# Trunk of latent attention, gated FFN, linear recurrence, mixture of experts

A Trainium2 kernel in raw Bass, and a series of changes to it. Each change is traced through the code, then its result is given.

The kernel runs latent attention, a dense gated feed-forward layer, a gated linear recurrence and a routed mixture of experts over 256 tokens. Weights stream through six slots of `raw`; `split_hi` and `split_lo` turn each slot into a high and a low part, and the tensor engine multiplies them into eight PSUM banks. The per-slot semaphores `landed`, `hi_done`, `lo_done` and `used` order the load, the two splits and the last matmul that reads the slot. In the expert part, slots 0 and 1 hold the gate weights, 2 and 3 the up weights, 4 and 5 the down weights, and every step of an expert uses each slot once. The first step of an expert also runs `combine`, which multiplies the previous expert's output by `onehot_T` for `add_results` to add to `res`, and the last step gathers the tokens of the next expert.

## The inputs

The reference program's inputs, by name, type and shape:

~~~text
x: float32 [1, 256, 1024]
positions: int32 [1, 256]
norm_mix: float32 [2, 1024]
norm_ffn: float32 [2, 1024]
norm_final: float32 [1024]
mla_w_in: float32 [1, 1024, 672]
mla_q_norm: float32 [1, 384]
mla_kv_norm: float32 [1, 256]
mla_w_uq: float32 [1, 384, 1536]
mla_w_ukv: float32 [1, 256, 2048]
mla_w_o: float32 [1, 1024, 1024]
lru_w_in: float32 [1, 1024, 2048]
lru_conv_w: float32 [1, 4, 1024]
lru_conv_b: float32 [1, 1024]
lru_w_a: float32 [1, 8, 128, 128]
lru_b_a: float32 [1, 1024]
lru_w_x: float32 [1, 8, 128, 128]
lru_b_x: float32 [1, 1024]
lru_lam: float32 [1, 1024]
lru_w_out: float32 [1, 1024, 1024]
pool_w_grp: float32 [0, 4, 256, 256]
pool_scale: float32 [0, 1024]
gmlp_w_in: float32 [0, 1024, 2048]
gmlp_ln_g: float32 [0, 1024]
gmlp_ln_b: float32 [0, 1024]
gmlp_w_s: float32 [0, 4, 128, 128]
gmlp_b_s: float32 [0, 4, 128]
gmlp_w_out: float32 [0, 1024, 1024]
ffn_w_gate: float32 [1, 1024, 3584]
ffn_w_up: float32 [1, 1024, 3584]
ffn_w_down: float32 [1, 3584, 1024]
moe_w_router: float32 [1, 1024, 8]
moe_w_gate: float32 [1, 8, 1024, 3584]
moe_w_up: float32 [1, 8, 1024, 3584]
moe_w_down: float32 [1, 8, 3584, 1024]
~~~

## The kernel

This version passes the check below. Parts that the changes do not touch are left out, as marked.

~~~python
from contextlib import ExitStack
import numpy as np
import concourse.bass as bass
from concourse import mybir
F32 = mybir.dt.float32
F32R = mybir.dt.float32r
BF16 = mybir.dt.bfloat16
I32 = mybir.dt.int32
ALU = mybir.AluOpType
ACT = mybir.ActivationFunctionType
AX = mybir.AxisListType.X
P = 128
BANK = 512
BIG = 3.0e38
ROUND = 1.5 * 2.0 ** 23
RMS_EPS = 1e-6
def trunk(nc, x, positions, norm_mix, norm_ffn, norm_final, mla_w_in, mla_q_norm, mla_kv_norm,
          mla_w_uq, mla_w_ukv, mla_w_o, lru_w_in, lru_conv_w, lru_conv_b, lru_w_a, lru_b_a,
          lru_w_x, lru_b_x, lru_lam, lru_w_out, ffn_w_gate, ffn_w_up, ffn_w_down, moe_w_router,
          moe_w_gate, moe_w_up, moe_w_down, out):
    T, D = x.shape[1], x.shape[2]
    TT, KT = T // P, D // P
    QR, KVR = mla_q_norm.shape[1], mla_kv_norm.shape[1]
    LAT = mla_w_in.shape[2]
    ROPE = LAT - QR - KVR
    HALF = ROPE // 2
    HEADS, V = 16, 64
    NOPE = V
    QK = NOPE + ROPE
    SCALE = float(QK) ** -0.5
    F = ffn_w_gate.shape[2]
    E = moe_w_router.shape[2]
    STEPS = F // BANK
    SLOT_TOKENS = P
    SLOTS = 6
    UNIT = 2048
    CONV = lru_conv_w.shape[1]
    assert T == 256 and D == 1024 and F % BANK == 0 and LAT == 672
    with ExitStack() as ctx:
        def sb(stack, name, shape, dt):
            return stack.enter_context(nc.sbuf_tensor(name, shape, dt))
        def sem(name):
            return ctx.enter_context(nc.semaphore(name))
# ... lines 44 to 58 left out
        psum = ctx.enter_context(nc.psum_tensor("psum", [P, 8, BANK], F32))
# ... lines 60 to 131 left out
        Q_BANKS = [(4, 5, 6), (0, 1, 2)]
        KV_BANKS = [(3, 7, 4, 5), (6, 0, 1, 2)]
        decay = gain_lru.rearrange("p (c t) -> p c t", t=T)
        drive = x_br[:, :, CONV - 1:]
        CB, BA, LAM = 32, 40, 56
# ... lines 137 to 144 left out
        FFN_BASE = 2
        LRU_BASE = FFN_BASE + STEPS
        MOE_BASE = [LRU_BASE + (13 - s + SLOTS - 1) // SLOTS for s in range(SLOTS)]
        def mla_use(n):
            return n % SLOTS, n // SLOTS + 1
        def lru_use(n):
            return n % SLOTS, LRU_BASE + n // SLOTS + 1
# ... lines 152 to 260 left out
        def slab(w, c0, n):
            return w[:, c0:c0 + n].rearrange("(k p) f -> p k f", p=P)
        def row_tiles(w, k0, n):
            return w[k0 * P:(k0 + n) * P, :].rearrange("(k p) f -> p k f", p=P)
        W_IN, W_UQ, W_UKV, W_O = 0, 3, 6, 8
        UQ, UKV = mla_w_uq.shape[2], mla_w_ukv.shape[2]
        IN_TILES = [(0, 3), (3, 3), (6, 2)]
# ... lines 268 to 271 left out
        L_X, L_AX, L_G, L_OUT = 0, 4, 5, 9
# ... lines 273 to 282 left out
        def unit(t, s, b):
            return t[:, s, 0:UNIT // b * b].rearrange("p (a b) -> p a b", b=b)
        def load(sp, use, src):
            s, n = use
            if not isinstance(n, int) or n > 1:
                sp.wait_ge(lo_done[s], n - 1)
            a, b = src.shape[1], src.shape[2]
            dst = raw[:, s, 0:a * b].rearrange("p (a b) -> p a b", b=b)
            sp.dma_start(dst, src).then_inc(landed[s], 16)
        def split_hi(act, use, width=UNIT):
            s, n = use
            act.wait_ge(landed[s], n * 16)
            if not isinstance(n, int) or n > 1:
                act.wait_ge(used[s], n - 1)
            act.activation(w_hi[:, s, 0:width], raw[:, s, 0:width], ACT.Copy).then_inc(hi_done[s], 1)
        def split_lo(eng, use, width=UNIT):
            s, n = use
            eng.wait_ge(hi_done[s], n)
            eng.tensor_tensor(w_lo[:, s, 0:width], raw[:, s, 0:width], w_hi[:, s, 0:width].bitcast(F32),
                              ALU.subtract).then_inc(lo_done[s], 1)
        def ready(pe, use):
            s, n = use
            pe.wait_ge(lo_done[s], n)
# ... lines 306 to 324 left out
        def xT_high(act, phase, dst):
            for t in range(TT):
                for h in range(2):
                    act.wait_ge(xT_ps, 4 * phase + 2 * t + h + 1)
                    act.activation(dst[:, 4 * h:4 * h + 4, t * P:(t + 1) * P],
                                   psum[:, 2 * t + h].rearrange("p (a b) -> p a b", b=P),
                                   ACT.Copy).then_inc(xT_hi, 1)
        def xT_low(dve, phase, dst, high):
            for t in range(TT):
                for h in range(2):
                    dve.wait_ge(xT_hi, 4 * phase + 2 * t + h + 1)
                    area = (slice(None), slice(4 * h, 4 * h + 4), slice(t * P, (t + 1) * P))
                    dve.tensor_tensor(dst[area], psum[:, 2 * t + h].rearrange("p (a b) -> p a b", b=P),
                                      high[area].bitcast(F32), ALU.subtract).then_inc(xT_lo, 1)
# ... lines 339 to 363 left out
            def moe_loads(e, j, step):
                for s in range(SLOTS):
                    load(sp, (s, step + (MOE_BASE[s] + 1)), moe_v[s // 2][e, s % 2, j])
# ... lines 367 to 380 left out
        def _(pool):
            links = [0]
            def link(ins):
                links[0] += 1
                ins.then_inc(pool_link, 1)
                pool.wait_ge(pool_link, links[0])
            def gain(n, dst, src):
                pool.dma_start(dst, src.partition_broadcast(P)).then_inc(gain_in[n], 16)
            gain(0, gain_mla[:], norm_mix[0])
            for n, w in enumerate([lru_conv_w[0].rearrange("w (c p) -> (w c) p", p=P)]
                                  + [a[0].rearrange("(c p) -> c p", p=P)
                                     for a in (lru_conv_b, lru_b_a, lru_b_x, lru_lam)]):
                at = 0 if n == 0 else 24 + 8 * n
                pool.dma_start(rows[at:at + w.shape[0], :], w).then_inc(small_in, 16)
            pool.dma_start(pos_i, positions[0].rearrange("(t p) -> t p", p=P)).then_inc(small_in, 16)
# ... lines 396 to 404 left out
            def inverse_roots(at, width):
                roots[0] += 1
                pool.wait_ge(var_ready, roots[0])
                r = rstd[:, at:at + width]
                pool.tensor_tensor(r, r, half[:, 0:1].broadcast_to([P, width]), ALU.pow).then_inc(rstd_ready, 1)
            def token_roots():
                for t in range(TT):
                    inverse_roots(t, 1)
# ... lines 413 to 436 left out
            def areas(t, width):
                return [k[:, t, 0:width, NOPE + 16 * 0:NOPE + 16], k[:, t, 0:width, NOPE + 16:NOPE + 32],
                        rope_area[:, 0:width, :]]
# ... lines 440 to 486 left out
            def pool_use(s, step):
                return s, step + (MOE_BASE[s] + 1)
# ... lines 489 to 497 left out
        def _(act):
            def copy(dst, src):
                return act.activation(dst, src, ACT.Copy)
            for n in range(W_IN, W_UQ):
                split_hi(act, mla_use(n), IN_TILES[n][1] * LAT)
            xT_high(act, 0, xTh_mla)
            for n in range(W_UQ, W_UKV):
                split_hi(act, mla_use(n), UQ)
            act.wait_ge(angles, 1)
            act.activation(trig[:], red[:], ACT.Sin).then_inc(trig_ready, 1)
            for t in range(TT):
                for b, (c0, c1) in enumerate([(0, BANK), (BANK, LAT)]):
                    if t == TT - 1 and b == 1:
                        act.wait_ge(used[mla_use(W_UQ - 1)[0]], 1)
                    else:
                        act.wait_ge(lat_ps, 2 * t + b + 1)
                    copy(latent[:, t, c0:c1], psum[:, 4 + 2 * t + b, 0:c1 - c0]).then_inc(lat_ready, 1)
            for n in range(W_UKV, W_O):
                split_hi(act, mla_use(n), UKV)
            for t in range(TT):
                for b, n in enumerate([4, 1]):
# ... lines 519 to 521 left out
            for t in range(TT):
                for b in range(3):
                    if t == TT - 1 and b == 2:
                        act.wait_ge(used[mla_use(W_UKV - 1)[0]], mla_use(W_UKV - 1)[1])
                    else:
                        act.wait_ge(q_ps, 3 * t + b + 1)
                    copy(q[:, t].rearrange("p h c -> p (h c)")[:, b * BANK:(b + 1) * BANK],
                         psum[:, Q_BANKS[t][b]]).then_inc(q_copied, 1)
            for n in range(W_O, W_O + 2):
                split_hi(act, mla_use(n))
            for t in range(TT):
                for b in (0, 1):
# ... lines 534 to 538 left out
            for n in range(W_O + 2, W_O + 4):
                split_hi(act, mla_use(n))
            def qk_copy(h):
                act.wait_ge(qkT_ps, h + 1)
                copy(qkT[0:QK, h % 2, :], psum[0:QK, h % 2, :]).then_inc(qkT_ready, 1)
            def exps(h):
                act.wait_ge(max_ready, h + 1)
                b = h % 2
                for r, (c0, c1) in enumerate([(0, P), (P, 3 * P)]):
                    act.activation(probs[:, b, c0:c1], probs[:, b, c0:c1], ACT.Exp, scale=SCALE,
                                   bias=nmx[:, 2 * b + r:2 * b + r + 1],
                                   accum_out=tot[:, 2 * b + r:2 * b + r + 1]).then_inc(exp_ready, 1)
            def pT_copy(h):
                act.wait_ge(probsT_ps, h + 1)
                copy(probs_T[:, h % 2, :], psum[:, 4 + h % 2, 0:3 * P]).then_inc(probsT_ready, 1)
            def o_high(g):
                act.wait_ge(o_ps, g + 1)
                copy(xTh_mla[:, g, :], psum[:, 6 + g % 2, 0:T]).then_inc(o_hi, 1)
# ... lines 557 to 565 left out
            for s in (0, 1):
                split_hi(act, (s, FFN_BASE + 1))
            act.wait_ge(sp_in, 1)
            act.activation(sp_t[:, 0], sp_t[:, 1], ACT.Exp, scale=-1.0).then_inc(sp_exp, 1)
            xT_high(act, 1, xTh_ffn)
            for s in (2, 3):
                split_hi(act, (s, FFN_BASE + 1))
            with act.Fori(0, STEPS) as i:
                split_hi(act, (4, i + FFN_BASE + 1))
                act.wait_ge(fg_ps, i + 1)
                act.activation(hid_f[:, 0], psum[:, 0], ACT.Tanh, scale=0.5).then_inc(f_tanh, 1)
                split_hi(act, (5, i + FFN_BASE + 1))
                act.wait_ge(used[1], i + FFN_BASE + 1)
                act.activation(hid_f[:, 1], psum[:, 2], ACT.Tanh, scale=0.5).then_inc(f_tanh, 1)
                for t in range(TT):
                    act.wait_ge(fT_ps, i * TT + t + 1)
                    copy(hTh_f[:, t], psum[:, 2 * t].rearrange("p (a b) -> p a b", b=P)).then_inc(fT_hi, 1)
                    for s in (2 * t, 2 * t + 1):
                        split_hi(act, (s, i + FFN_BASE + 2))
            s_ax = lru_use(L_AX)
            act.wait_ge(wx_landed, 16)
            split_hi(act, s_ax)
            xT_high(act, 2, xTh_lru)
            split_hi(act, lru_use(L_G))
            def x_copy(c):
                s, n = lru_use(L_X + c // 2)
                if c % 2 == 0:
                    act.wait_ge(xbr_ps, c // 2 + 1)
                else:
                    act.wait_ge(used[s], n)
                copy(x_br[:, c, CONV - 1:], psum[:, c % 2, 0:T]).then_inc(xbr_copied, 1)
            def xc_high(c):
                act.wait_ge(xc_ready, c + 1)
                if c > 1:
                    act.wait_ge(ri_ps, c - 1)
                copy(xch[:, c % 2], states[:, c]).then_inc(xc_hi, 1)
            def sigmoids(c):
                if c < KT - 1:
                    act.wait_ge(ri_ps, c + 1)
                else:
                    act.wait_ge(used[s_ax[0]], s_ax[1])
                for g, dst in enumerate([decay[:, c], drive[:, c]]):
                    act.activation(dst, psum[:, 2 + c % 2, g * T:(g + 1) * T], ACT.Sigmoid,
                                   bias=par[:, BA + g * KT + c:BA + g * KT + c + 1]).then_inc(ri_ready, 1)
            def gate_out(c, func):
                s, n = lru_use(L_G + c // 2)
                if c % 2 == 0:
                    act.wait_ge(gate_ps, c // 2 + 1)
                else:
                    act.wait_ge(used[s], n)
                act.activation(gate_br[:, c, :], psum[:, 4 + c % 4, 0:T], func).then_inc(gate_copied, 1)
            SPLITS = {2: L_G + 1, 4: L_G + 2, 6: L_G + 3, 8: L_OUT, 9: L_OUT + 1, 10: L_OUT + 2}
            for i in range(KT + 3):
# ... lines 619 to 624 left out
                if i in SPLITS:
                    split_hi(act, lru_use(SPLITS[i]))
            for h in range(2):
                s4 = slice(4 * h, 4 * h + 4)
# ... lines 629 to 640 left out
            gate_out(5, ACT.Gelu_apprx_tanh)
            split_hi(act, lru_use(L_OUT + 3))
            gate_out(6, ACT.Gelu_apprx_tanh)
            gate_out(7, ACT.Gelu_apprx_tanh)
# ... lines 645 to 648 left out
            for s in (1, 2):
                split_hi(act, (s, MOE_BASE[s] + 1))
            act.wait_ge(wr_in, 16)
            copy(wr_hi[:], wr[:]).then_inc(wr_hi_s, 1)
            split_hi(act, (0, MOE_BASE[0] + 1))
            xT_high(act, 3, xTh_moe)
            split_hi(act, (3, MOE_BASE[3] + 1))
            act.wait_ge(logit_ps, 1)
            copy(logits_T[:], psum[0:E, 4, 0:T]).then_inc(logit_copied, 1)
            for t in range(TT):
                copy(xn_hi[:, t], xn_moe[:, t]).then_inc(xnh_ready, 1)
            act.wait_ge(top_diff, 1)
            act.activation(rs[:, 3], rs[:, 2], ACT.Exp).then_inc(top_exp, 1)
            act.wait_ge(plan_ready, 1)
            n_pass = act.value_load(n_pass_i[0:1, 0:1], min_val=1, max_val=2)
            def xg_high(n):
                for b in range(2):
                    act.wait_ge(gather_ps, n * 2 + (b - 1))
                    copy(xg_hi[:, 4 * b:4 * b + 4, :],
                         psum[:, 6 + b].rearrange("p (a b) -> p a b", b=P)).then_inc(xg_hi_s, 1)
            def onehot_T_copy(n):
                act.wait_ge(ohT_ps, n)
                copy(onehot_T[:], psum[:, 1, 256:512].rearrange("p (a b) -> p a b", b=P)).then_inc(ohT_ready, 1)
            def use(s, step):
                return s, step + (MOE_BASE[s] + 1)
            def step_work(step, more=True, first=None, last=None):
                if first is not None:
                    act.wait_ge(used[5], use(5, step)[1] - 1)
                    for b in range(2):
                        copy(y_hi[:, b * BANK:(b + 1) * BANK], psum[:, 4 + b]).then_inc(y_hi_s, 1)
                split_hi(act, use(4, step))
                act.wait_ge(mg_ps, step + 1)
                act.activation(hid_m[:, 0:256], psum[:, 0, 0:256], ACT.Tanh, scale=0.5).then_inc(m_tanh, 1)
                split_hi(act, use(5, step))
                act.wait_ge(used[1], use(1, step)[1])
                act.activation(hid_m[:, 256:512], psum[:, 2, 0:256], ACT.Tanh, scale=0.5).then_inc(m_tanh, 1)
                for b in range(2):
                    if b == 1 and more:
                        for s in (0, 1):
                            split_hi(act, use(s, step + 1))
                    act.wait_ge(mT_ps, step * 2 + (b + 1))
                    copy(hTh_m[:, 2 * b:2 * b + 2],
                         psum[:, 2 * b, 256:512].rearrange("p (a b) -> p a b", b=P)).then_inc(mT_hi, 1)
                if first is not None:
                    onehot_T_copy(first + 2)
                if last is not None:
                    xg_high(last + 2)
                if more:
                    for s in (2, 3):
                        split_hi(act, use(s, step + 1))
            def expert_work(p, e, more):
                step, count = p * (E * STEPS) + e * STEPS, p * (E + 1) + e
                step_work(step, first=count)
                with act.Fori(1, STEPS - 1) as j:
                    step_work(step + j)
                step_work(step + (STEPS - 1), more=more, last=count)
            with act.Fori(0, n_pass) as p:
                xg_high(p * (E + 1) + 1)
                onehot_T_copy(p * (E + 1) + 1)
                with act.Fori(0, E - 1) as e:
                    expert_work(p, e, True)
                expert_work(p, E - 1, False)
                act.wait_ge(used[5], use(5, p * (E * STEPS))[1] + (E * STEPS - 1))
                for b in range(2):
                    copy(y_hi[:, b * BANK:(b + 1) * BANK], psum[:, 4 + b]).then_inc(y_hi_s, 1)
                with act.If(n_pass > p + 1):
                    for s in range(4):
                        split_hi(act, use(s, p * (E * STEPS) + E * STEPS))
        @block.tensor
        def _(pe):
            pe.wait_ge(const, 1)
            transpose_tokens(pe, 0, xn_mla)
            pe.wait_ge(xT_lo, 4)
            for t in range(TT):
                if t == 1:
                    pe.wait_ge(cols_ready, 1)
                    pe.transpose(psum[:, 0, 0:TT], pos_f, ident[0:TT, 0:TT]).then_inc(rows_ps, 1)
                    pe.transpose(psum[:, 1, 0:64], rows[0:64, :], ident[0:64, 0:64]).then_inc(rows_ps, 1)
                for b, (c0, c1) in enumerate([(0, BANK), (BANK, LAT)]):
                    terms, marks = [], {}
                    last = t == TT - 1 and b == 1
                    for n, (k0, nk) in enumerate(IN_TILES):
                        if t == 0 and b == 0:
                            ready(pe, mla_use(n))
                        s = mla_use(n)[0]
                        for a in range(nk):
                            tok = slice(t * P, (t + 1) * P)
                            terms.append((xTh_mla[:, k0 + a, tok], xTl_mla[:, k0 + a, tok],
                                          unit(w_hi, s, LAT)[:, a, c0:c1], unit(w_lo, s, LAT)[:, a, c0:c1]))
                        if last:
                            marks[len(terms) - 1] = used[s]
                    if not last:
                        marks[len(terms) - 1] = lat_ps
                    product(pe, psum[:, 4 + 2 * t + b, 0:c1 - c0], terms, marks=marks)
# ... lines 743 to 751 left out
            def up_projection(first, tiles, k0, banks, done):
                for t in range(TT):
                    pe.wait_ge(c_lo_s, 2 * (t + 1))
                    for b, bank in enumerate(banks[t]):
                        terms, marks = [], {}
                        last = t == TT - 1 and b == len(banks[t]) - 1
                        for a in range(tiles):
                            s = mla_use(first + a)[0]
# ... lines 760 to 763 left out
                            terms.append((c_hi[:, k0 + a, tok], c_lo[:, k0 + a, tok], w_hi[:, s, cols], w_lo[:, s, cols]))
                            if last:
                                marks[a] = used[s]
                        if not last:
                            marks[tiles - 1] = done
                        for sm, n in BANK_FREE.get((first, t, b), ()):
                            pe.wait_ge(sm, n)
                        product(pe, psum[:, bank], terms, marks=marks)
            BANK_FREE = {
# ... lines 773 to 780 left out
            def transpose_qk(h):
                if h >= 2:
                    pe.wait_ge(qkT_ready, h - 1)
                for n, src in enumerate([q[:, 0, h], q[:, 1, h], k[:, 0, h], k[:, 1, h]]):
                    mm = pe.transpose(psum[0:QK, h % 2, n * P:(n + 1) * P], src, ident[:])
                mm.then_inc(qkT_ps, 1)
# ... lines 787 to 817 left out
            for i in range(HEADS + 4):
# ... lines 819 to 824 left out
                if i < HEADS:
                    transpose_qk(i)
            def out_projection(use, first, hT, lT, done, rest=None):
                for t in range(TT):
                    for b in range(2):
                        terms, marks = [], {}
                        last = t == TT - 1 and b == 1
                        for a in range(KT):
                            s = use(first + a // 2)[0]
                            if t == 0 and b == 0 and a % 2 == 0:
                                ready(pe, use(first + a // 2))
                            tok, cols = slice(t * P, (t + 1) * P), slice(b * BANK, (b + 1) * BANK)
                            terms.append((hT[:, a, tok], lT[:, a, tok], unit(w_hi, s, D)[:, a % 2, cols],
                                          unit(w_lo, s, D)[:, a % 2, cols]))
                            if last and a % 2 == 1:
                                marks[a] = used[s]
                        if not last:
                            marks[KT - 1] = done
                        if t == 0 and b == 0 and rest is not None:
                            product(pe, psum[:, 0], terms[0:4], stop=False)
                            pe.wait_ge(*rest)
                            product(pe, psum[:, 0], terms[4:8], start=False, marks={3: done})
                        else:
                            product(pe, psum[:, 2 * t + b], terms, marks=marks)
            pe.wait_ge(o_lo, HEADS // 2)
# ... lines 850 to 856 left out
                def half_layer(w, t, bank, marks):
                    if t == 0:
                        for s in (2 * w, 2 * w + 1):
                            ready(pe, (s, i + FFN_BASE + 1))
                    tok = slice(t * P, (t + 1) * P)
                    product(pe, psum[:, bank], [
                        (xTh_ffn[:, a, tok], xTl_ffn[:, a, tok], unit(w_hi, 2 * w + a // 4, BANK)[:, a % 4],
                         unit(w_lo, 2 * w + a // 4, BANK)[:, a % 4]) for a in range(KT)], marks=marks)
                def transpose_hidden(t):
                    pe.wait_ge(f_hid, i * TT + (t + 1))
                    for a in range(4):
                        mm = pe.transpose(psum[:, 2 * t, a * P:(a + 1) * P], hid_f[:, t, a * P:(a + 1) * P], ident[:])
                    mm.then_inc(fT_ps, 1)
                def down(t, b, marks):
                    product(pe, psum[:, 4 + 2 * t + b], [
                        (hTh_f[:, t, a], hTl_f[:, t, a],
                         unit(w_hi, 4 + a // 2, D)[:, a % 2, b * BANK:(b + 1) * BANK],
                         unit(w_lo, 4 + a // 2, D)[:, a % 2, b * BANK:(b + 1) * BANK]) for a in range(4)],
                        start=False, stop=False, marks=marks)
# ... lines 876 to 891 left out
            def channels(first, c, bank, done):
# ... lines 893 to 896 left out
                product(pe, psum[:, bank, 0:T], [
                    (unit(w_hi, s, 256)[:, a, cols], unit(w_lo, s, 256)[:, a, cols], xTh_lru[:, a], xTl_lru[:, a])
                    for a in range(KT)], marks={KT - 1: done if c % 2 == 0 else used[s]})
            def gates_of(c):
                s, n = lru_use(L_AX)
# ... lines 902 to 906 left out
                for g in range(2):
                    wg_hi = unit(w_hi, s, P)[:, g * KT + c]
                    wg_lo = unit(w_lo, s, P)[:, g * KT + c]
                    product(pe, psum[:, 2 + c % 2, g * T:(g + 1) * T],
                            [(wg_hi, wg_lo, xch[:, c % 2], xcl[:, c % 2])],
                            marks={} if g == 0 else {0: ri_ps if c < KT - 1 else used[s]})
            for i in range(KT + 2):
                if i < KT:
# ... lines 915 to 956 left out
                    mm.then_inc(gather_ps, 1)
            def transpose_onehot():
                for t in range(TT):
                    mm = pe.transpose(psum[:, 1, 256 + t * P:256 + (t + 1) * P], onehot[:, t].bitcast(F32), ident[:])
                mm.then_inc(ohT_ps, 1)
            def use(s, step):
                return s, step + (MOE_BASE[s] + 1)
            def expert_step(step, first=None, last=None):
                def half_layer(w, f, bank, marks):
                    if f == 0:
                        for s in (2 * w, 2 * w + 1):
                            ready(pe, use(s, step))
                    cols = slice(f * 256, (f + 1) * 256)
                    product(pe, psum[:, bank, 0:256], [
                        (xg_hi[:, a], xg_lo[:, a], unit(w_hi, 2 * w + a // 4, BANK)[:, a % 4, cols],
                         unit(w_lo, 2 * w + a // 4, BANK)[:, a % 4, cols]) for a in range(KT)], marks=marks)
                def transpose_hidden(f):
                    pe.wait_ge(m_hid, step * 2 + (f + 1))
                    for a in range(2):
                        mm = pe.transpose(psum[:, 2 * f, 256 + a * P:256 + (a + 1) * P],
                                          hid_m[:, (2 * f + a) * P:(2 * f + a + 1) * P], ident[:])
                    mm.then_inc(mT_ps, 1)
                def down(f, b, marks):
                    product(pe, psum[:, 4 + b], [
                        (hTh_m[:, 2 * f + a], hTl_m[:, 2 * f + a],
                         unit(w_hi, 4 + f, D)[:, a, b * BANK:(b + 1) * BANK],
                         unit(w_lo, 4 + f, D)[:, a, b * BANK:(b + 1) * BANK]) for a in range(2)],
                        start=False, stop=False, marks=marks)
                half_layer(0, 0, 0, {KT - 1: mg_ps})
                half_layer(1, 0, 1, {KT - 1: mu_ps})
                if first is not None:
                    combine(first, 0)
                half_layer(0, 1, 2, {3: used[0], 7: used[1]})
                if first is not None:
                    combine(first, 1)
                transpose_hidden(0)
                if first is not None:
                    transpose_onehot()
                half_layer(1, 1, 3, {3: used[2], 7: used[3]})
                if first is not None:
                    for b in range(2):
                        pe.matmul(psum[:, 4 + b, 0:P], zeros[:], zeros[:], start=True, stop=False,
                                  skip_group_check=True)
                if last is not None:
                    pe.wait_ge(added, last * 4 + 5)
                    gather(last + 2)
                ready(pe, use(4, step))
                pe.wait_ge(mT_lo, step * 2 + 1)
                down(0, 0, {})
                transpose_hidden(1)
                down(0, 1, {1: used[4]})
                ready(pe, use(5, step))
                pe.wait_ge(mT_lo, step * 2 + 2)
                down(1, 0, {})
                down(1, 1, {1: used[5]})
            def combine(count, t):
                if t == 0:
                    pe.wait_ge(y_lo_s, count * 2 + 2)
                    pe.wait_ge(ohT_ready, count + 1)
                    pe.wait_ge(xg_lo_s, count * 2 + 2)
                else:
                    pe.wait_ge(added, count * 4 + 3)
                for b in range(2):
                    cols = slice(b * BANK, (b + 1) * BANK)
                    pe.matmul(psum[:, 6 + b], onehot_T[:, t], y_hi[:, cols], start=True, stop=False)
                    pe.matmul(psum[:, 6 + b], onehot_T[:, t], y_lo[:, cols], start=False,
                              stop=True).then_inc(comb_ps, 1)
            with pe.Fori(0, n_pass) as p:
                pe.wait_ge(added, p * (4 * (E + 1)) + 1)
                for b in range(2):
                    for a in range(4):
                        pe.matmul(psum[:, 4 + b, a * P:(a + 1) * P], zeros[:], zeros[:], start=True, stop=True)
                gather(p * (E + 1) + 1)
                transpose_onehot()
                with pe.Fori(0, E) as e:
# ... lines 1032 to 1035 left out
                    with pe.Fori(1, STEPS - 1) as j:
                        expert_step(p * (E * STEPS) + e * STEPS + j)
                    expert_step(step + (STEPS - 1), last=count)
                for t in range(TT):
                    combine(p * (E + 1) + E, t)
        @block.vector
        def _(dve):
            links = [0]
            var_count = [0]
            def link(ins):
                links[0] += 1
                ins.then_inc(link_s, 1)
                dve.wait_ge(link_s, links[0])
                return ins
# ... lines 1050 to 1058 left out
            def norm(t, xn, gain, arrived, done=xn_ready):
                inverse_rms(1, [res[:, t]], [xn[:, t]], D, at=t)
                dve.wait_ge(arrived, 16)
                dve.scalar_tensor_tensor(out=xn[:, t], in0=res[:, t], scalar=rstd[:, t:t + 1], in1=gain[:],
                                         op0=ALU.mult, op1=ALU.mult).then_inc(done, 1)
# ... lines 1064 to 1103 left out
            for t in range(TT):
                for n, (c0, c1) in enumerate(parts):
# ... lines 1106 to 1109 left out
                    if n == 0:
                        link(ins)
                    else:
                        ins.then_inc(c_ready, 1)
            for t in range(TT):
# ... lines 1115 to 1123 left out
            for t in range(TT):
                for b in (2, 3):
                    if t == TT - 1 and b == 3:
                        dve.wait_ge(used[mla_use(W_O - 1)[0]], mla_use(W_O - 1)[1])
                    else:
                        dve.wait_ge(kv_ps, 4 * t + b + 1)
                    src = psum[:, KV_BANKS[t][b]].rearrange("p (h c) -> p h c", h=4)
# ... lines 1131 to 1146 left out
            def normalize(h):
                b = h % 2
                dve.wait_ge(exp_ready, 2 * h + 2)
                link(dve.reciprocal(inv[:, 2 * b:2 * b + 2], tot[:, 2 * b:2 * b + 2]))
                link(dve.tensor_scalar(probs[:, b, 0:P], probs[:, b, 0:P], inv[:, 2 * b:2 * b + 1], None, ALU.mult))
                dve.tensor_scalar(probs[:, b, P:3 * P], probs[:, b, P:3 * P], inv[:, 2 * b + 1:2 * b + 2], None,
                                  ALU.mult).then_inc(probs_ready, 1)
            def o_low(g):
                dve.wait_ge(o_hi, g + 1)
                dve.tensor_tensor(xTl_mla[:, g, :], psum[:, 6 + g % 2, 0:T], xTh_mla[:, g, :].bitcast(F32),
                                  ALU.subtract).then_inc(o_lo, 1)
# ... lines 1158 to 1166 left out
            def add_projection(t, done, last_use):
                for b in range(2):
                    if t == TT - 1 and b == 1:
                        dve.wait_ge(used[last_use[0]], last_use[1])
                    else:
                        dve.wait_ge(done, 2 * t + b + 1)
                    r = res[:, t, b * BANK:(b + 1) * BANK]
                    link(dve.tensor_tensor(r, r, psum[:, 2 * t + b], ALU.add))
# ... lines 1175 to 1200 left out
            def f_silu(i, t):
                dve.wait_ge(f_tanh, i * TT + (t + 1))
                dve.scalar_tensor_tensor(out=hid_f[:, t], in0=hid_f[:, t], scalar=1.0, in1=psum[:, 2 * t],
                                         op0=ALU.add, op1=ALU.mult).then_inc(f_mid, 1)
            def f_times_up(i, t):
                dve.wait_ge(f_mid, i * TT + (t + 1))
                if t == 0:
                    dve.wait_ge(fu_ps, i + 1)
                else:
                    dve.wait_ge(used[3], i + FFN_BASE + 1)
                dve.scalar_tensor_tensor(out=hid_f[:, t], in0=hid_f[:, t], scalar=0.5, in1=psum[:, 2 * t + 1],
                                         op0=ALU.mult, op1=ALU.mult).then_inc(f_hid, 1)
            def f_hT_low(i, t):
                dve.wait_ge(fT_hi, i * TT + (t + 1))
                dve.tensor_tensor(hTl_f[:, t], psum[:, 2 * t].rearrange("p (a b) -> p a b", b=P),
                                  hTh_f[:, t].bitcast(F32), ALU.subtract).then_inc(fT_lo, 1)
# ... lines 1217 to 1228 left out
            for t in range(TT):
                if t == 0:
                    dve.wait_ge(fd_ps, STEPS)
                else:
                    dve.wait_ge(used[5], FFN_BASE + STEPS)
                for b in range(2):
# ... lines 1235 to 1251 left out
            def xc_low(c):
                dve.wait_ge(xc_hi, c + 1)
                dve.tensor_tensor(xcl[:, c % 2], states[:, c], xch[:, c % 2].bitcast(F32),
                                  ALU.subtract).then_inc(xc_lo, 1)
            def drive_and_log(c):
                dve.wait_ge(ri_ready, 2 * c + 2)
                link(dve.tensor_tensor(drive[:, c], drive[:, c], states[:, c], ALU.mult))
                dve.tensor_scalar(decay[:, c], decay[:, c], sp_t[:, 7, c:c + 1], None,
                                  ALU.mult).then_inc(log_a, 1)
# ... lines 1261 to 1280 left out
            for h in range(2):
                s4 = slice(4 * h, 4 * h + 4)
                dve.wait_ge(state_ready, 4 * h + 4)
                if h == 0:
                    dve.wait_ge(gelu_ready, 1)
                else:
                    dve.wait_ge(gate_copied, KT)
                dve.tensor_tensor(states[:, s4], states[:, s4], gate_br[:, s4], ALU.mult).then_inc(y_ready, 1)
# ... lines 1289 to 1306 left out
            def spread(a):
                return a.unsqueeze(2).broadcast_to([P, TT, E])
            def first_of_max(src, top, tmp, hot):
                link(dve.tensor_reduce(top, src, AX, ALU.max))
                link(dve.tensor_tensor(tmp, src, spread(top), ALU.is_equal))
                link(dve.scalar_tensor_tensor(out=tmp, in0=tmp, scalar=-64.0, in1=expert_no[:], op0=ALU.mult,
                                              op1=ALU.add))
                link(dve.tensor_reduce(rs[:, 7], tmp, AX, ALU.min))
                link(dve.tensor_tensor(hot, tmp, spread(rs[:, 7]), ALU.is_equal))
# ... lines 1316 to 1339 left out
            n_pass = dve.value_load(n_pass_i[0:1, 0:1], min_val=1, max_val=2)
            def one_hot(e):
                for t in range(TT):
                    dve.tensor_scalar(onehot[:, t], slot_no[:], key[:, t, bass.ds(e, 1)], None,
                                      ALU.is_equal).then_inc(onehot_ready, 1)
            def xg_low(n):
                for b in range(2):
                    dve.wait_ge(xg_hi_s, n * 2 + (b - 1))
                    dve.tensor_tensor(xg_lo[:, 4 * b:4 * b + 4, :], psum[:, 6 + b].rearrange("p (a b) -> p a b", b=P),
                                      xg_hi[:, 4 * b:4 * b + 4, :].bitcast(F32), ALU.subtract).then_inc(xg_lo_s, 1)
            def use(s, step):
                return s, step + (MOE_BASE[s] + 1)
            def y_low(n):
                for b in range(2):
                    cols = slice(b * BANK, (b + 1) * BANK)
                    dve.wait_ge(y_hi_s, n * 2 + (b - 1))
                    dve.tensor_tensor(y_lo[:, cols], psum[:, 4 + b], y_hi[:, cols].bitcast(F32),
                                      ALU.subtract).then_inc(y_lo_s, 1)
            def add_results(count, e, t):
                for b in range(2):
                    dve.wait_ge(comb_ps, count * 4 + (2 * t + b + 1))
                    r = res[:, t, b * BANK:(b + 1) * BANK]
                    dve.scalar_tensor_tensor(out=r, in0=psum[:, 6 + b], scalar=gates[:, t, bass.ds(e, 1)],
                                             in1=r, op0=ALU.mult, op1=ALU.add).then_inc(added, 1)
            def step_work(step, more=True, first=None, last=None):
                def silu(f):
                    cols = slice(256 * f, 256 * (f + 1))
                    dve.wait_ge(m_tanh, step * 2 + (f + 1))
                    dve.scalar_tensor_tensor(out=hid_m[:, cols], in0=hid_m[:, cols], scalar=1.0,
                                             in1=psum[:, 2 * f, 0:256], op0=ALU.add, op1=ALU.mult).then_inc(m_mid, 1)
                def times_up(f):
                    cols = slice(256 * f, 256 * (f + 1))
                    dve.wait_ge(m_mid, step * 2 + (f + 1))
                    if f == 0:
                        dve.wait_ge(mu_ps, step + 1)
                    else:
                        dve.wait_ge(used[3], use(3, step)[1])
                    dve.scalar_tensor_tensor(out=hid_m[:, cols], in0=hid_m[:, cols], scalar=0.5,
                                             in1=psum[:, 2 * f + 1, 0:256], op0=ALU.mult,
                                             op1=ALU.mult).then_inc(m_hid, 1)
                def hT_low(f):
                    dve.wait_ge(mT_hi, step * 2 + (f + 1))
                    dve.tensor_tensor(hTl_m[:, 2 * f:2 * f + 2], psum[:, 2 * f, 256:512].rearrange("p (a b) -> p a b", b=P),
                                      hTh_m[:, 2 * f:2 * f + 2].bitcast(F32), ALU.subtract).then_inc(mT_lo, 1)
                if first is not None:
                    y_low(first[0] + 1)
                split_lo(dve, use(4, step))
                silu(0)
                times_up(0)
                if first is not None:
                    dve.wait_ge(added, first[0] * 4 + 1)
                    add_results(*first, 0)
                silu(1)
                hT_low(0)
                if first is not None:
                    add_results(*first, 1)
                times_up(1)
                if more:
                    split_lo(dve, use(0, step + 1))
                hT_low(1)
                if first is not None:
                    dve.wait_ge(ohT_ps, first[0] + 2)
                    one_hot(first[1] + 1)
                if last is not None:
                    xg_low(last[0] + 2)
                if more:
                    for s in (2, 3):
                        split_lo(dve, use(s, step + 1))
            def expert_work(p, e, more):
                step, count = p * (E * STEPS) + e * STEPS, p * (E + 1) + e
                step_work(step, first=(count, e))
                with dve.Fori(1, STEPS - 1) as j:
                    step_work(step + j)
                step_work(step + (STEPS - 1), more=more, last=(count, e))
            dve.sem_inc(pass_over, 1)
            with dve.Fori(0, n_pass) as p:
                dve.wait_ge(pass_over, p + 1)
                one_hot(0)
                xg_low(p * (E + 1) + 1)
                with dve.Fori(0, E - 1) as e:
                    expert_work(p, e, True)
                expert_work(p, E - 1, False)
                y_low(p * (E + 1) + (E + 1))
                dve.wait_ge(added, p * (4 * (E + 1)) + 4 * E + 1)
                for t in range(TT):
                    add_results(p * (E + 1) + E, E, t)
                dve.wait_ge(added, p * (4 * (E + 1)) + 4 * (E + 1) + 1)
                dve.tensor_scalar(key[:, :, 0:E], key[:, :, 0:E], float(-SLOT_TOKENS), None,
                                  ALU.add).then_inc(pass_over, 1)
                with dve.If(n_pass > p + 1):
                    for s in (0, 2, 3):
                        split_lo(dve, use(s, p * (E * STEPS) + E * STEPS))
            for t in range(TT):
                norm(t, xn_out, gain_out, gain_in[5], out_ready)
_INS = ["x", "positions", "norm_mix", "norm_ffn", "norm_final", "mla_w_in", "mla_q_norm", "mla_kv_norm",
        "mla_w_uq", "mla_w_ukv", "mla_w_o", "lru_w_in", "lru_conv_w", "lru_conv_b", "lru_w_a", "lru_b_a",
        "lru_w_x", "lru_b_x", "lru_lam", "lru_w_out", "ffn_w_gate", "ffn_w_up", "ffn_w_down", "moe_w_router",
        "moe_w_gate", "moe_w_up", "moe_w_down"]
def kernel(**inputs):
    import numpy as _np
    import concourse.bacc as _bacc
    from concourse import mybir as _mybir
# ... lines 1442 to 1444 left out
    for name in _INS:
        a = _np.ascontiguousarray(inputs[name])
        arrays[f"in_{name}"] = a
        args.append(nc.dram_tensor(f"in_{name}", a.shape, _mybir.dt.from_np(a.dtype), kind="ExternalInput").ap())
    out = nc.dram_tensor("out", inputs["x"].shape, _mybir.dt.float32, kind="ExternalOutput").ap()
# ... lines 1450 to 1453 left out
~~~

## The check

Each version is built for the chip and then run in the instruction-level simulator with its race detector on. The run must end, and the outputs must be finite and agree with the reference within bounds. A version can fail by a data race (a PSUM bank conflict among them), a semaphore race, a deadlock, NaN or inf, wrong values, a read of memory that it has not written, or a refusal by the build. The simulator fills memory that was never written with NaN and refuses most reads of bytes that still belong to an earlier tile.

## Change 1, to the kernel above

~~~diff
--- before.py
+++ after.py
@@ -684,17 +684,18 @@
                 act.activation(hid_m[:, 256:512], psum[:, 2, 0:256], ACT.Tanh, scale=0.5).then_inc(m_tanh, 1)
                 for b in range(2):
                     if b == 1 and more:
-                        for s in (0, 1):
+                        for s in (0, 1, 2) if last is not None else (0, 1):
                             split_hi(act, use(s, step + 1))
                     act.wait_ge(mT_ps, step * 2 + (b + 1))
                     copy(hTh_m[:, 2 * b:2 * b + 2],
                          psum[:, 2 * b, 256:512].rearrange("p (a b) -> p a b", b=P)).then_inc(mT_hi, 1)
-                if first is not None:
-                    onehot_T_copy(first + 2)
                 if last is not None:
                     xg_high(last + 2)
+                if first is not None:
+                    act.wait_ge(comb_ps, first * 4 + 4)
+                    onehot_T_copy(first + 2)
                 if more:
-                    for s in (2, 3):
+                    for s in (3,) if last is not None else (2, 3):
                         split_hi(act, use(s, step + 1))
             def expert_work(p, e, more):
                 step, count = p * (E * STEPS) + e * STEPS, p * (E + 1) + e
~~~

In the last step of an expert, the scalar engine now calls split_hi for slot 2 before the second hTh_m copy, and onehot_T_copy moves after xg_high and gains a wait on comb_ps. Two things are to be checked: whether used[2] reaches the awaited count without needing that second hTh_m copy, and whether comb_ps reaches first * 4 + 4 without needing the onehot_T that the copy then writes.

`split_hi` for `use(2, step + 1)` waits for `used[2]` at `step + MOE_BASE[2] + 1`, which `half_layer(1, 1, 3, {3: used[2], 7: used[3]})` of the running step supplies. With `f == 1` that call has no `ready` wait, and `first` is `None` in a last step, so only earlier half layers and `transpose_hidden(0)` precede it in the step. The transpose needs `m_hid` at `step * 2 + 1` from `times_up(0)`, which rests on slot 4's split, the first tanh and `mu_ps`, all earlier. The second `hTh_m` copy is not in that chain. The closing loop drops to `(3,)`, so slot 2 still gets one split.

Each `combine` adds two to `comb_ps`, so the calls for tiles 0 and 1 reach `first * 4 + 4`. The call for tile 0 waits for `ohT_ready` at `count + 1`, given by an earlier copy, and the call for tile 1 waits for `added`, given by `add_results(*first, 0)`; the copy in question makes `ohT_ready` `first + 2`. Both calls precede `transpose_hidden(0)`, whose `mT_ps` the first `hTh_m` copy awaited. The Trainium skill ("TensorE: Matmul & The Clock Gate") has matmuls complete in program order, so the new wait is already met.

Verdict: it passes the check.

Result: the version passed the check.

## Change 2, on top of change 1

~~~diff
--- before.py
+++ after.py
@@ -684,7 +684,7 @@
                 act.activation(hid_m[:, 256:512], psum[:, 2, 0:256], ACT.Tanh, scale=0.5).then_inc(m_tanh, 1)
                 for b in range(2):
                     if b == 1 and more:
-                        for s in (0, 1, 2) if last is not None else (0, 1):
+                        for s in (0, 1, 2):
                             split_hi(act, use(s, step + 1))
                     act.wait_ge(mT_ps, step * 2 + (b + 1))
                     copy(hTh_m[:, 2 * b:2 * b + 2],
@@ -695,8 +695,7 @@
                     act.wait_ge(comb_ps, first * 4 + 4)
                     onehot_T_copy(first + 2)
                 if more:
-                    for s in (3,) if last is not None else (2, 3):
-                        split_hi(act, use(s, step + 1))
+                    split_hi(act, use(3, step + 1))
             def expert_work(p, e, more):
                 step, count = p * (E * STEPS) + e * STEPS, p * (E + 1) + e
                 step_work(step, first=count)
@@ -988,13 +987,12 @@
                 if first is not None:
                     combine(first, 0)
                 half_layer(0, 1, 2, {3: used[0], 7: used[1]})
-                if first is not None:
-                    combine(first, 1)
                 transpose_hidden(0)
                 if first is not None:
                     transpose_onehot()
                 half_layer(1, 1, 3, {3: used[2], 7: used[3]})
                 if first is not None:
+                    combine(first, 1)
                     for b in range(2):
                         pe.matmul(psum[:, 4 + b, 0:P], zeros[:], zeros[:], start=True, stop=False,
                                   skip_group_check=True)
@@ -1387,25 +1385,24 @@
                 split_lo(dve, use(4, step))
                 silu(0)
                 times_up(0)
+                silu(1)
+                hT_low(0)
                 if first is not None:
                     dve.wait_ge(added, first[0] * 4 + 1)
                     add_results(*first, 0)
-                silu(1)
-                hT_low(0)
-                if first is not None:
-                    add_results(*first, 1)
                 times_up(1)
                 if more:
                     split_lo(dve, use(0, step + 1))
                 hT_low(1)
-                if first is not None:
-                    dve.wait_ge(ohT_ps, first[0] + 2)
-                    one_hot(first[1] + 1)
                 if last is not None:
                     xg_low(last[0] + 2)
                 if more:
                     for s in (2, 3):
                         split_lo(dve, use(s, step + 1))
+                if first is not None:
+                    add_results(*first, 1)
+                    dve.wait_ge(ohT_ps, first[0] + 2)
+                    one_hot(first[1] + 1)
             def expert_work(p, e, more):
                 step, count = p * (E * STEPS) + e * STEPS, p * (E + 1) + e
                 step_work(step, first=(count, e))
~~~

Slot 2's split_hi moves early in every step, combine(first, 1) follows the half layer into bank 3, and the vector engine runs add_results and one_hot later. Two things are to be checked: whether onehot_T keeps its contents until combine(first, 1) has read them, and whether the new vector order can reach add_results(*first, 0) before the tensor engine's wait on added blocks what it needs.

The tensor engine reads `onehot_T[:, 1]` in `combine(first, 1)`, and the scalar engine rewrites `onehot_T` in `onehot_T_copy(first + 2)`. The line `act.wait_ge(comb_ps, first * 4 + 4)` stands before that copy. The two calls of `combine` add two each, so the fourth increment of the count belongs to the last matmul that reads `onehot_T`. The contents hold until then.

`combine(first, 1)` waits for `added` at `count * 4 + 3`, which `add_results(*first, 0)` supplies. Before it the vector engine now runs `silu(1)`, needing `used[1]` through the second tanh, and `hT_low(0)`, needing `mT_ps` through the first `hTh_m` copy. `half_layer(0, 1, 2, ...)` and `transpose_hidden(0)` give both, and both precede the wait.

Afterwards `times_up(1)` needs `used[3]` and slot 2's early split needs `used[2]`; `half_layer(1, 1, 3, ...)` raises both, also ahead of the wait. `transpose_hidden(1)` then needs `hT_low(0)` and `times_up(1)`, which precede `hT_low(1)`. Slot 3's split stands behind the second `hTh_m` copy and, through `onehot_T_copy` and the wait before it, behind `combine(first, 1)` and `transpose_onehot()`; it does not need the late `add_results(*first, 1)`. No wait points back.

Verdict: it passes the check.

Result: the version passed the check.

## Change 3, to the kernel above

~~~diff
--- before.py
+++ after.py
@@ -689,13 +689,13 @@
                     act.wait_ge(mT_ps, step * 2 + (b + 1))
                     copy(hTh_m[:, 2 * b:2 * b + 2],
                          psum[:, 2 * b, 256:512].rearrange("p (a b) -> p a b", b=P)).then_inc(mT_hi, 1)
-                if first is not None:
-                    onehot_T_copy(first + 2)
                 if last is not None:
                     xg_high(last + 2)
+                if first is not None:
+                    act.wait_ge(comb_ps, first * 4 + 4)
+                    onehot_T_copy(first + 2)
                 if more:
-                    for s in (2, 3):
-                        split_hi(act, use(s, step + 1))
+                    split_hi(act, use(3, step + 1))
             def expert_work(p, e, more):
                 step, count = p * (E * STEPS) + e * STEPS, p * (E + 1) + e
                 step_work(step, first=count)
~~~

In the scalar engine's step_work, onehot_T_copy moves after xg_high and gains a wait on comb_ps, and the closing loop over slots 2 and 3 becomes one split_hi for slot 3. Two things are to be checked: whether comb_ps reaches first * 4 + 4 without needing the awaiting copy, and whether hi_done[2] reaches the count that split_lo for slot 2 awaits in each step.

`combine(first, 0)` and `combine(first, 1)` add two each to `comb_ps`, which makes `first * 4 + 4`. The first waits for `ohT_ready` at `count + 1`, given by an earlier copy, the second for `added`, given by `add_results(*first, 0)`, and both stand before `transpose_hidden(0)`, whose `mT_ps` the scalar engine has already awaited. The moved copy is not needed for its own wait.

Within a step, slots 0 and 1 are split between the two `hTh_m` copies, 4 and 5 around the first tanh, and slot 3 at the end. No line of `step_work` splits slot 2 any more. The split before the loops brings `hi_done[2]` to `MOE_BASE[2] + 1`, enough for step 0 only.

At the end of step 0 the vector engine's `split_lo` for `use(2, 1)` waits for `MOE_BASE[2] + 2` and stops. In step 1 the tensor engine finishes `half_layer(0, 0, 0, ...)` and stops at `ready` for slot 2, since `lo_done[2]` is one short. `half_layer(0, 1, 2, ...)` behind it would raise `used[1]`, for which the scalar engine waits before step 1's second tanh. Its only remaining split of slot 2 is at the end of the pass, so the circle closes.

Verdict: it deadlocks.

Result: the version deadlocked.

~~~text
DeadlockException: Deadlock detected!
simulate(): machine quiescent with 9 timeline(s) still parked — deadlock:
  Core 0: ACT waits for PE, PE waits for DVE, DVE waits for ACT.
  The program has branches, so an instruction said to be still to come may never run.
  Core 0: ACT is stuck at I-1070 (Activation, kernel.py:684): used1 (Sem119) is 12 and must be >= 13. PE I-2994 (Matmult, kernel.py:313) adds 1 on each pass of its loop, and PE is stuck in that loop at I-3110; 2 more instructions would add to it.
  Core 0: PE is stuck at I-3110 (EventSemaphore, just before kernel.py:311): lo_done2 (Sem114) is 12 and must be >= 13. DVE I-4357 (TensorTensor, kernel.py:301) would add 1, but DVE is stuck at it; 5 more instructions would add to it.
[cut]
~~~
